# A change to a kernel

A Trainium2 kernel in Tile. Each change is traced through the code before it is run; then its result is given, and at the end why.

## The inputs

From the reference program:

~~~python
D_MODEL = 1024
BATCH = 1
SEQ = 512
DEPTH = 2
N_MIXERS = 2
CHUNK = 64
A_HEADS = 8
A_DK = 128
A_DV = 128
A_CONV = 5
A_W = A_HEADS * A_DK
A_VW = A_HEADS * A_DV
A_CONV_CH = 2 * A_W + A_VW
A_IN = 2 * A_W + 2 * A_VW + 4 * A_HEADS
B_HEADS = 4
B_DK = 128
B_DV = 256
B_RANK = 16
B_TAU = 16.0
B_KW = B_HEADS * B_DK
B_VW = B_HEADS * B_DV
B_IN = 2 * B_KW + 2 * B_VW + 2 * B_RANK
D_FF = 4 * D_MODEL
DEEPNORM_ALPHA = (2 * DEPTH) ** 0.25
DEEPNORM_BETA = (8 * DEPTH) ** -0.25
LN_EPS = 1e-5
RMS_EPS = 1e-6
N_A_LAYERS = (DEPTH + 1) // 2
N_B_LAYERS = DEPTH // 2
kernel_name = "hybrid_gdn_gla_deepnorm_encoder"
F32 = jnp.float32
_drawn_inputs = setup_inputs
def setup_inputs(seed: int = 0) -> dict:
    key = jax.random.key(seed)
    ks = jax.random.split(key, 20)
    nrm = jax.random.normal
    x = nrm(ks[0], (BATCH, SEQ, D_MODEL), F32)
    a_w_in = nrm(ks[1], (N_A_LAYERS, D_MODEL, A_IN), F32) * D_MODEL ** -0.5
    a_conv = nrm(ks[2], (N_A_LAYERS, A_CONV, A_CONV_CH), F32) * A_CONV ** -0.5
    a_alog = jnp.log(jax.random.uniform(ks[3], (N_A_LAYERS, 2, A_HEADS), F32, 1.0, 16.0))
    dt = jnp.exp(jax.random.uniform(ks[4], (N_A_LAYERS, 2, A_HEADS), F32, math.log(1e-3), math.log(1e-1)))
    a_dt_bias = dt + jnp.log(-jnp.expm1(-dt))
    a_norm_g = 1.0 + 0.02 * nrm(ks[5], (N_A_LAYERS, A_DV), F32)
    a_w_out = nrm(ks[6], (N_A_LAYERS, A_VW, D_MODEL), F32) * (A_VW ** -0.5 * DEEPNORM_BETA)
    b_w_in = nrm(ks[7], (N_B_LAYERS, D_MODEL, B_IN), F32) * D_MODEL ** -0.5
    b_gate_w2 = nrm(ks[8], (N_B_LAYERS, 2, B_RANK, B_KW), F32) * B_RANK ** -0.5
    b_gate_b = 0.1 * nrm(ks[9], (N_B_LAYERS, 2, B_KW), F32)
    b_norm_g = 1.0 + 0.02 * nrm(ks[10], (N_B_LAYERS, B_DV), F32)
    b_w_out = nrm(ks[11], (N_B_LAYERS, B_VW, D_MODEL), F32) * (B_VW ** -0.5 * DEEPNORM_BETA)
    ln1_g = 1.0 + 0.02 * nrm(ks[12], (DEPTH, D_MODEL), F32)
    ln1_b = 0.02 * nrm(ks[13], (DEPTH, D_MODEL), F32)
    mlp_w1 = nrm(ks[14], (DEPTH, D_MODEL, D_FF), F32) * D_MODEL ** -0.5
    mlp_w2 = nrm(ks[15], (DEPTH, D_FF, D_MODEL), F32) * (D_FF ** -0.5 * DEEPNORM_BETA)
    ln2_g = 1.0 + 0.02 * nrm(ks[16], (DEPTH, D_MODEL), F32)
    ln2_b = 0.02 * nrm(ks[17], (DEPTH, D_MODEL), F32)
    return {"x": x, "a_w_in": a_w_in, "a_conv": a_conv, "a_alog": a_alog, "a_dt_bias": a_dt_bias,
            "a_norm_g": a_norm_g, "a_w_out": a_w_out, "b_w_in": b_w_in, "b_gate_w2": b_gate_w2,
            "b_gate_b": b_gate_b, "b_norm_g": b_norm_g, "b_w_out": b_w_out, "ln1_g": ln1_g,
            "ln1_b": ln1_b, "mlp_w1": mlp_w1, "mlp_w2": mlp_w2, "ln2_g": ln2_g, "ln2_b": ln2_b}
def setup_inputs(seed=0):
    import zlib
    import numpy as np
    out = dict(_drawn_inputs(seed))
    spreads = {}
    factors = {'a_norm_g': 8.0, 'b_gate_b': 6.308, 'b_norm_g': 8.0}
    for name, (base, spread) in spreads.items():
        noise = np.random.default_rng([zlib.crc32(name.encode()), seed]).standard_normal(out[name].shape)
        drawn = base * np.exp(spread * noise) if base else spread * noise
        out[name] = __import__('jax').numpy.asarray(drawn.astype(out[name].dtype))
    for name, factor in factors.items():
        out[name] = (out[name] * factor).astype(out[name].dtype)
    return out
~~~

## The kernel

This version passes the check below. Parts that the changes do not touch are left out, as marked.

~~~python
import contextlib
import math
import numpy as np
import concourse.bass as bass
from concourse import mybir
from concourse.masks import make_identity
F32 = mybir.dt.float32
F32R = mybir.dt.float32r
BF16 = mybir.dt.bfloat16
F16 = mybir.dt.float16
AF = mybir.ActivationFunctionType
ALU = mybir.AluOpType
AX = mybir.AxisListType
PSUM = bass.MemoryType.PSUM
P = 128
S = 512
D = 1024
KT = D // P
NT = S // P
# ... lines 20 to 23 left out
class Ctx:
    def __init__(self, tc, nc, pools):
        self.tc, self.nc = tc, nc
        self.const, self.big, self.wst, self.whl, self.small = pools
# ... lines 28 to 30 left out
        self.xth = self.xtl = self.xt = None
# ... lines 32 to 34 left out
    def dma(self, out, in_):
        self.dma_i += 1
        eng = self.nc.sync
        eng.dma_start(out, in_)
    def exp_ln_after(self, ins):
        with self.tc.issue_after(ins.ins):
            self.nc.scalar.preload_act_table_set("natural_log_exp_and_others")
# ... lines 42 to 49 left out
        last = traced[-1]
# ... lines 51 to 63 left out
            self.psum = {tag: es.enter_context(self.tc.tile_pool(name="ps" + tag, bufs=n, space=PSUM))
                         for tag, n in bufs.items()}
            yield
    def bank(self, shape, dt, name, tag):
        return self.psum[tag].tile(list(shape), dt, name=name, tag=tag)
    def split(self, src, shape, pool=None):
        nc = self.nc
        if pool is None:
            hi = self.whl.tile(shape, F32R, name="wh", tag="wh")
            lo = self.whl.tile(shape, F32R, name="wl", tag="wl")
        else:
            if len(pool) == 2:
                both = pool[0].tile([P, 4, 512], F32R, name="wb", tag=pool[1], bufs=3)
                hi, lo = both[:, 0:2, :], both[:, 2:4, :]
                nc.scalar.copy(hi, src)
                self.low = nc.vector.tensor_tensor(lo, src, hi.bitcast(F32), ALU.subtract)
                return hi, lo
            pool, hi, lo, bufs = pool
            hi = pool.tile(shape, F32R, name=hi, tag=hi, bufs=bufs)
            lo = pool.tile(shape, F32R, name=lo, tag=lo, bufs=bufs)
        nc.scalar.copy(hi, src)
        self.low = nc.vector.tensor_tensor(lo, src, hi.bitcast(F32), ALU.subtract)
        return hi, lo
    def split_by_dma(self, src, shape):
        nc = self.nc
        hi = self.whl.tile(shape, F32R, name="wh", tag="wh")
        lo = self.whl.tile(shape, F32R, name="wl", tag="wl")
        nc.scalar.copy(hi, src)
        nc.scalar.mul(lo, hi.bitcast(F32), -1.0)
        nc.gpsimd.dma_start(lo, src, accum_op=ALU.add)
        return hi, lo
    def wcols(self, w, c0, n=P, pool=None, by_dma=False):
        st = self.wst.tile([P, KT, n], F32, name="wst", tag="wst")
        self.dma(st, w[:, c0:c0 + n].rearrange("(k p) n -> p k n", p=P))
        return self.split_by_dma(st, [P, KT, n]) if by_dma else self.split(st, [P, KT, n], pool)
    def wrows(self, w, r0, c0, pool=None):
        st = self.wst.tile([P, 2, 512], F32, name="wst", tag="wst")
        self.dma(st, w[r0:r0 + 2 * P, c0:c0 + 512].rearrange("(k p) n -> p k n", p=P))
        return self.split(st, [P, 2, 512], pool)
    def mm3(self, ps, ah, al, bh, bl, start, stop, stick=False, **kw):
        mm = self.nc.tensor.matmul
        mm(ps, ah, bh, start=start, stop=False, **kw)
        with self.tc.high_priority() if stick else contextlib.nullcontext():
            mm(ps, ah, bl, start=False, stop=False, **kw)
            mm(ps, al, bh, start=False, stop=stop, **kw)
# ... lines 109 to 112 left out
        hi = both[:, :, :n * times]
# ... lines 114 to 123 left out
    def proj_cm(self, w, c0, tag, n=P, name="pj", parts=None):
        wh, wl = parts or self.wcols(w, c0, n)
        ps = self.bank([P, S], F32, name=name, tag=tag)
# ... lines 127 to 146 left out
        self.xth = self.big.tile([P, KT, S], F32R, name="xth", tag="xth")
        self.xtl = self.big.tile([P, KT, S], F32R, name="xtl", tag="xtl")
    def xpose(self, t, src, tags=("tp",), qs=(0, 1), warm=None):
# ... lines 150 to 170 left out
        src = self.xt[t]
# ... lines 172 to 178 left out
        st = self.small.tile([P, 2, 6], F32, name="bst", tag="bst1", bufs=3)
# ... lines 180 to 210 left out
    def load_ln(self, g, b, tile, after=None):
# ... lines 212 to 220 left out
    def layernorm(self, z, out, par, last=False, split=1):
        nc = self.nc
        w = 512 // split
        st = self.small.tile([P, 2 * split, 6], F32, name="bst", tag=f"bst{split}", bufs=(4, 3, 2)[split])
# ... lines 225 to 267 left out
    def out_last(self, w, ks, lhs, z, tags, par, homes=None, xtags=("tp",), late=0, room=None):
# ... lines 269 to 273 left out
        def part(t, hf, js):
# ... lines 275 to 279 left out
            for i in js:
                ah, al = lhs(ks[i], sl)
                wh, wl = ws[hf][i // 2]
# ... lines 283 to 303 left out
def mlp(c, w1, w2, g, b, left, before=None, out=None):
    tc, nc = c.tc, c.nc
    V, A, T = nc.vector, nc.scalar, nc.tensor
    G = 4
    GF = FF // G // P
    HF = GF // 2
    HT = S // 2
    with c.banks(pj=2, X=2, Y=2, Z=2), tc.tile_pool(name="mlp", bufs=2) as pool:
# ... lines 312 to 323 left out
        def raw():
            return pool.tile([P, 2, 512], F32, name="w2r", tag="w2r", bufs=8)
        def load(gi, i, j, after=None):
            for q in range(2):
                load_part(gi, i, j, q, after)
        def load_part(gi, i, j, q, after=None):
            blocks[i, j, q] = t = raw()
            r = (gi * GF + i * HF + 2 * q) * P
            ins = nc.sync.dma_start(t, w2[r:r + 2 * P, 512 * j:512 * j + 512].rearrange("(k p) n -> p k n", p=P))
# ... lines 333 to 342 left out
        def combos():
            f = lambda t: t.bitcast(F32)
            tmp = pool.tile([P, 2, HF, HT], F32, name="tx", tag="h", bufs=3)
            u, v = tmp[:, 0], tmp[:, 1]
            a12, a21, a22 = x_block(0, 1), x_block(1, 0), x_block(1, 1)
            op = {1: x_block(0, 0), 2: a12, 4: a22}
            def pair_of(i, src, dst):
                A.copy(dst[0], src)
                V.tensor_tensor(dst[1], src, f(dst[0]), ALU.subtract)
                op[i] = dst
            def diff(out, a, b):
                V.tensor_tensor(out, f(a[0]), f(b[0]), ALU.subtract)
                V.tensor_tensor(out, out, f(a[1]), ALU.add)
                V.tensor_tensor(out, out, f(b[1]), ALU.subtract)
            def neg(out, a, b):
                V.scalar_tensor_tensor(out, a, -1.0, f(b[0]), ALU.mult, ALU.subtract)
                V.tensor_tensor(out, out, f(b[1]), ALU.subtract)
            diff(v, a22, a21)
            yield op
            pair_of(5, v, t_pair(0))
            yield op
            diff(u, op[1], a21)
            yield op
            neg(v, u, a22)
            yield op
            pair_of(6, v, t_pair(1))
            yield op
            if before:
                for t in range(NT):
                    c.affine(t, lnp)
                    yield op
            neg(v, v, a12)
            yield op
            pair_of(3, v, t_pair(2))
            yield op
            while not_done:
                yield op
            pair_of(7, u, a21)
        def urgent():
            return tc.high_priority()
        def pairs(op, hs):
# ... lines 384 to 388 left out
                    raws[n, i] = t = c.wst.tile([P, KT, P], F32, name="wst", tag="wst")
# ... lines 390 to 392 left out
            def half(n, i, k):
                return raws[n, i][:, K * k:K * k + K, :]
            def halves(i, j, t):
                ws[i], ws[j] = [[x[:, K * k:K * k + K, :] for x in t] for k in range(2)]
            def first(n):
# ... lines 398 to 410 left out
            def bank():
                return c.bank([P, S], F32, name="pq", tag="pj")[:, :HT]
# ... lines 413 to 461 left out
        def pair(src, where="ah"):
            return c.split(src, [P, HF, HT], pool=ring(where))
        def add(t, hf, ps, op=ALU.add, cs=slice(0, 512)):
# ... lines 465 to 491 left out
        def seconds(hs, tail):
            seq = [(gi, i) for gi in range(G - 1) for i in (1, 2, 5, 6, 7, 3, 4)]
            left = {}
            def operand(gi, i):
                a11, a12, a21, a22 = quarters(hs[gi])
# ... lines 497 to 517 left out
            for m, (gi, i) in enumerate(seq):
# ... lines 519 to 525 left out
                for u in range(4):
                    q, j = divmod(u, 2)
                    wh, wl = parts[gi, i][q]
                    ah, al = left[gi, i]
                    sl = slice(j * P, (j + 1) * P)
# ... lines 531 to 552 left out
        def last(gi, hs):
            a, ws = {}, {}
            def home(tag, shape):
                if tag == "wst":
                    return c.wst.tile(shape, F32R, name=tag, tag=tag)
# ... lines 558 to 560 left out
            def two(x, shape, hi, lo):
                hi, lo = home(hi, shape), home(lo, shape)
# ... lines 563 to 591 left out
            def part(ps, t, hf, ks, cs=slice(0, 512)):
                sl = slice(t % 2 * P, t % 2 * P + P)
                for k in ks:
                    wh, wl = ws[4 * hf + k // 2]
# ... lines 596 to 599 left out
            for t in range(NT):
                pss = [c.bank([P, 512], F32, name="pl", tag="YZX"[(2 * t + hf) % 3]) for hf in range(2)]
                end = out is not None and t == NT - 1
                for k0 in (0, HF) if t == 0 else (0,):
                    for hf in range(2):
# ... lines 605 to 612 left out
                        else:
                            part(pss[hf], t, hf, range(HF))
                            if hf and out is None:
# ... lines 616 to 619 left out
                c.layernorm(c.xh(t), c.xh(t), par, last=out is not None or t == NT - 1, split=1 + end)
                if end:
                    for hf, q in enumerate((nc.sync, nc.scalar)):
                        q.dma_start(out[t * P:(t + 1) * P, 512 * hf:512 * hf + 512], c.xh(t)[hf])
                elif out is not None:
# ... lines 625 to 628 left out
        if before:
            rows = iter(pool.tile([P, 4, 4, P], F32, name="yt", tag="h", bufs=3)[:, i] for i in range(4))
            c.cols = (c.cols[0], lambda: next(rows))
        between = {}
        for j, t in enumerate(left):
            for q, run in enumerate(c.xposes(t, "Y", "Z")):
                between[(2, 4 * q) if j == len(left) - 1 else (0, 4 + 3 * q)] = run
        with c.in_order(mybir.EngineType.PE), c.in_order(mybir.EngineType.Pool):
            hs = {0: h}
            tail = last(G - 1, hs)
            units = seconds(hs, tail)
            halves = c.proj_halves(specs, between)
            for f, ps in enumerate(halves):
# ... lines 642 to 646 left out
            combo = combos()
            def run(n):
                for _ in range(n):
                    next(combo, None)
            op = next(combo)
# ... lines 652 to 654 left out
            for f in range(4, GF):
                nw = c.wcols(w1, (f + 1) * P) if f + 1 < GF else None
                run(1 if f == 6 else 2)
                done = feature(f, h, w)
                w = nw
                if f in (4, 5):
                    load_part(0, 1, 1, f % 2, done)
                if f == 5:
                    load(0, 1, 0, acts[-1])
                if f == 6:
                    next(units)
                    next(work)
            not_done.clear()
            for _ in combo:
                pass
            with c.in_order(mybir.EngineType.Activation):
                for _ in work:
                    next(units)
                next(units, None)
            par.extend(c.load_ln(g, b, ln_tile(), acts[-1]))
            for _ in tail:
                pass
def load_x(c, x, tags, zero):
    c.new_xt()
    c.new_x()
    for t in range(NT):
        c.dma(c.xt[t], x[t * P:(t + 1) * P, :])
    idle = c.bank([P, S], F32, name="idle", tag="pj")
    def warm(n=1):
        for _ in range(n):
# ... lines 685 to 689 left out
def sel_masks(c, pool, tmp, mark):
# ... lines 691 to 693 left out
    for w in (1, 2, 4, 8, 16, 32, 64, 128):
        f = tmp().rearrange("p (a b) -> p a b", b=w)
        first = nc.gpsimd.memset(f, 1.0)
        if w == 1:
            c.after(first, mark)
# ... lines 699 to 714 left out
B_H, B_DV = 4, 256
class GlaConst:
    def __init__(self, c, pool, gate_b, norm_g, cols, ln):
        self.pool = pool
        self.load = lambda: (c.ln_cols(cols, *ln), self.fetch(c, pool, gate_b, norm_g))
    def fetch(self, c, pool, gate_b, norm_g):
        nc = c.nc
        self.gb = pool.tile([P, 2, B_H], F32, name="gb", bufs=1)
        ins = nc.gpsimd.dma_start(self.gb, gate_b.rearrange("n (h p) -> p n h", p=P), allow_slow_non_contiguous=True)
        c.after(ins, c.low)
        self.ngb = pool.tile([P, 2, B_H], F32, name="ngb", bufs=1)
        nc.gpsimd.tensor_scalar(self.ngb, self.gb, -1.0, None, ALU.mult)
        self.gcol = pool.tile([P, B_DV // P], F32, name="gcol", bufs=1)
        ins = nc.gpsimd.dma_start(self.gcol, norm_g.rearrange("(i p) -> p i", p=P), allow_slow_non_contiguous=True)
        c.after(ins, c.low)
def gla(c, gc, w_in, gate_w2, w_out, cols):
    tc, nc = c.tc, c.nc
    H = B_H
    with c.banks(ac=2, tp=2, X=2, Y=2), tc.tile_pool(name="gla", bufs=2) as pool, \
            tc.tile_pool(name="keep", bufs=1, space=bass.MemoryType.DRAM) as keep:
        o_tiles = {}
        def o_pair(hs):
            if hs not in o_tiles:
                names = (("oth", "otl"), ("c7", "c3"))[hs]
                o_tiles[hs] = [pool.tile([P, KT // 2, S], F32R, name=("oth", "otl")[i], tag=names[i], bufs=1) for i in range(2)]
            return o_tiles[hs]
        gst = c.wst.tile([P, KT, 32], F32, name="gst", tag="wst")
        base = 2 * H * P + 2 * H * B_DV
        c.dma(gst, w_in[:, base:base + 32].rearrange("(k p) n -> p k n", p=P))
        specs = [(c.stack(gst, 3), "gps", "ac")]
        specs += [(c.wcols(w_in, c0), nm, "XY"[nm == "pjk"]) for c0, nm in ((0, "pjq"), (H * P, "pjk"))]
        with c.in_order(mybir.EngineType.PE):
            gps, *qk0 = c.proj_halves(specs, dict(zip(((2, 0), (2, 4)), c.xposes(NT - 1, "tp", "tp"))))
        low = slice(64, 96)
        gl3 = pool.tile([P, S], F32R, name="gl3", tag="gl3", bufs=1)
        nc.scalar.copy(gl3, gps)
        nc.vector.tensor_tensor(gl3[low, :], gps[low, :], gl3[low, :].bitcast(F32), ALU.subtract)
        w2f = c.wst.tile([P, 2, S], F32, name="w2f", tag="wst")
        nc.gpsimd.memset(w2f, 0.0)
        for d in range(2):
            for i in range(4):
                r = 32 * i + 16 * d
                c.dma(w2f[r:r + 16, d, :], gate_w2[d])
        low = slice(32, 64)
        w23 = pool.tile([P, 2, S], F32R, name="w23", tag="w23", bufs=1)
        nc.scalar.copy(w23, w2f)
        nc.vector.tensor_tensor(w23[low], w2f[low], w23[low].bitcast(F32), ALU.subtract)
        g = (gl3, w23, gc.gb, gc.ngb, gc.gcol)
        heads = [GlaHead(c, pool, h, w_in, g, gc.masks, o_pair) for h in range(H)]
        z = []
        kept = keep.tile([S, D], F32, name="kept")
        for t in range(NT):
            c.dma(kept[t * P:(t + 1) * P, :], c.xt[t])
        lhs = lambda k, sl: tuple(t[:, k % 4, sl] for t in o_pair(k // 4))
        early = list(range(KT // 2))
        vr = GlaValues(c, pool, w_in, heads)
        with c.in_order(mybir.EngineType.PE):
            list(heads[0].qk(qk0))
# ... lines 773 to 780 stand in the diff
                c.new_xt()
                for t in range(NT):
                    c.dma(c.xt[t], kept[t * P:(t + 1) * P, :])
                    z.append(c.xh(t))
                yield from c.out_pieces(w_out, early, lhs, z, ("X", "Y"))
            work = stream()
# ... lines 787 to 805 stand in the diff
            behind(99)
        c.new_x()
        return c.out_last(w_out, list(range(KT // 2, KT)), lhs, z, ("X", "Y"), cols,
# ... lines 809 to 826 stand in the diff
        K2, HT = KT // 4, S // 2
# ... lines 828 to 833 stand in the diff
        t = [pool.tile([P, K2, HT], F32, name="ct", tag="qd", bufs=2) for i in range(2)]
        half = lambda x, i: x[:, i * K2:(i + 1) * K2, :]
        def plus(out, x):
            G.dma_start(out, x, accum_op=ALU.add)
        def low_by_dma(lo, hi, src):
            A.mul(lo, f(hi), -1.0)
            plus(lo, src)
        A.mul(n21, f(a21[1]), -1.0)
        V.tensor_tensor(v, f(a22[0]), f(a21[0]), ALU.subtract)
        plus(v, f(a22[1]))
        plus(v, n21)
        yield
        V.tensor_tensor(u, f(a11[0]), f(a21[0]), ALU.subtract)
        plus(u, f(a11[1]))
        plus(u, n21)
        A.mul(n22, f(a22[1]), -1.0)
        yield
        op[5] = [c.big.tile([P, KT // 2, HT], F32R, name="cb", tag=n) for n in ("xt0", "xt1")]
        A.copy(op[5][0], v)
        V.tensor_tensor(op[5][1], v, f(op[5][0]), ALU.subtract)
        yield
        op[6] = [c.big.tile([P, KT // 2, HT], F32R, name="cb", tag=n) for n in ("xt2", "xt3")]
        for k in range(2):
            V.scalar_tensor_tensor(t[k], half(u, k), -1.0, f(half(a22[0], k)), ALU.mult, ALU.subtract)
            plus(t[k], half(n22, k))
        for k in range(2):
            A.mul(n12[k], f(half(a12[1], k)), -1.0)
        yield
        for k in range(2):
            hi, lo = [half(x, k) for x in op[6]]
            A.copy(hi, t[k])
            low_by_dma(lo, hi, t[k])
        yield
        home = [pool.tile([P, KT // 2, S], F32R, name=n, tag=n, bufs=1) for n in ("c7", "c3")]
        op[7], op[3] = [[whole(x, i) for i in range(2)] for x in home]
        A.copy(op[7][0], u)
        low_by_dma(op[7][1], op[7][0], u)
        yield
        for k in range(2):
            V.scalar_tensor_tensor(t[k], t[k], -1.0, f(half(a12[0], k)), ALU.mult, ALU.subtract)
            plus(t[k], n12[k])
        yield
        for k in range(2):
            hi, lo = [half(x, k) for x in op[3]]
# ... lines 878 to 889 stand in the diff
        def fetch(t, i, j, q, add):
            rows = slice((4 * i + 2 * q) * P, (4 * i + 2 * q + 2) * P)
            v0 = 2 * B_H * P + (h + j) * B_DV
            for n, c0 in enumerate((v0, v0 + B_H * B_DV)):
                dst = t[:, :, n * B_DV:(n + 1) * B_DV]
                src = self.w_in[rows, c0:c0 + B_DV].rearrange("(k p) n -> p k n", p=P)
                if add:
                    G.dma_start(dst, src, accum_op=ALU.add)
# ... lines 898 to 924 stand in the diff
            if i == 1:
                X = [c.bank([P, 2 * B_DV], F32, name="pjv", tag="X") for _ in range(2)]
            elif i in (2, 5):
                Y = [c.bank([P, 2 * B_DV], F32, name="pjv", tag="Y") for _ in range(2)]
            bk = Y if i in (2, 5, 3) else X
            for un in range(4):
                q, j = divmod(un, 2)
                if nx and j == 0:
                    split(nx, q)
                    nn = {2: 6, 5: 7, 6: 4, 7: 3}.get(nx if nx != 2 else None)
                    if i == 1:
                        pass
                    if nx == 5:
                        load(6, q)
                        load(7, q)
                    elif nx == 6:
                        load(4, q)
                    elif nx == 7:
                        load(3, q)
                if j == 1:
                    next(first, None)
                wh, wl = ws[i, q]
                ah, al = self.op[i]
                sl = slice(j * P, (j + 1) * P)
                for k in (2 * q, 2 * q + 1):
                    c.mm3(bk[j], ah[:, k, sl], al[:, k, sl], wh[:, k % 2, :], wl[:, k % 2, :],
                          i in (1, 2, 5) and k == 0, k == 3, skip_group_check=True)
                if q:
                    with c.tc.high_priority():
                        if i == 1:
                            A.copy(vs[0][:, j, :], X[j])
                        elif i == 2:
                            V.tensor_tensor(vs[0][:, j, :], vs[0][:, j, :], Y[j], ALU.add)
                        elif i == 5:
                            A.mul(vs[1][:, 2 + j, :], Y[j], -1.0)
                        elif i == 6:
                            A.mul(vs[1][:, j, :], X[j], -1.0)
                        elif i == 7:
                            V.tensor_tensor(vs[1][:, 2 + j, :], vs[1][:, 2 + j, :], X[j], ALU.subtract)
                        elif i == 4:
                            A.copy(vs[0][:, 2 + j, :], X[j])
                        else:
                            V.tensor_tensor(vs[1][:, j, :], vs[1][:, j, :], Y[j], ALU.subtract)
                if i == order[-1] and un == 3:
                    for x in vs:
                        last = A.activation(x[:, :, B_DV:], x[:, :, B_DV:], AF.Silu)
                    c.exp_ln_after(last)
                yield
class GlaHead:
    def __init__(self, c, pool, h, w_in, consts, masks, o_pair):
        self.c, self.pool, self.h, self.w_in = c, pool, h, w_in
        self.consts, self.masks, self.o_pair = consts, masks, o_pair
    def t2(self, name, bufs=2):
        return self.pool.tile([P, S], F32, name=name, tag=name, bufs=bufs)
    def gates(self, d):
        c, h = self.c, self.h
        V, A = c.nc.vector, c.nc.scalar
        gl3, w23, gb, ngb, _ = self.consts
        if d == 0:
            self.F = self.pool.tile([P, 2, S], F32, name="F", tag="F", bufs=2)
        ps = c.bank([P, S], F32, name="lg", tag="tp")
        c.nc.tensor.matmul(ps, w23[:, d, h * P:(h + 1) * P], gl3, start=True, stop=True)
        e = self.t2("ge", 1)
        A.activation(e, ps, AF.Abs, bias=gb[:, d, h:h + 1])
        A.activation(e, e, AF.Exp, scale=-1.0)
        A.activation(e, e, AF.Ln, bias=1.0)
        r = self.t2("gr", 1)
        A.activation(r, ps, AF.Relu, bias=ngb[:, d, h:h + 1], scale=-1.0)
        V.tensor_tensor(r, r, e, ALU.add)
        A.activation(self.F[:, 1 - d, :], r, AF.Exp, scale=-1.0 / 16.0)
    def qk(self, ps=None):
        c, h = self.c, self.h
        A = c.nc.scalar
        self.q, self.k = self.t2("q"), self.t2("k")
        for i, (t, nm) in enumerate(((self.q, "pjq"), (self.k, "pjk"))):
            if ps is None:
                wh, wl = c.wcols(self.w_in, (i * B_H + h) * P, by_dma=False)
                bk = c.bank([P, S], F32, name=nm, tag="XY"[i])
                for k in range(KT):
                    c.mm3(bk, wh[:, k, :], wl[:, k, :], c.xth[:, k, :], c.xtl[:, k, :], k == 0, k == KT - 1)
                    if k % 2:
                        if k == KT - 1:
# ... lines 1007 to 1010 left out
    def keep(self, i, t, ps):
        if i == 0:
            self.c.nc.scalar.mul(t, ps, float(P) ** -0.5)
        else:
            self.c.nc.scalar.copy(t, ps)
    def levels(self):
        c, pool, q, k = self.c, self.pool, self.q, self.k
        V, A, T = c.nc.vector, c.nc.scalar, c.nc.tensor
        t2 = self.t2
        F = self.F
# ... lines 1021 to 1028 left out
        def score(kh, qh):
            ps = c.bank([P, NT, P], F32, name="scp", tag="ac")
            for n in range(NT):
                sl = slice(n * P, (n + 1) * P)
                T.matmul(ps[:, n, :], kh[:, sl], qh[:, sl], start=True, stop=True)
# ... lines 1034 to 1037 left out
        A.mul(k2, k, 2.0)
        s = 1
        while s < P:
            qh = t2("qh")
            V.tensor_tensor(blk(qh, s), blk(q, s), diag(F, s), ALU.mult)
# ... lines 1043 to 1048 left out
            def bc(i, half, idx):
                return blk(F[:, i, :], s)[:, :, half, idx:idx + 1].to_broadcast([P, nb, s])
            for i in range(2):
                e = blk(E[:, i, :], s)[:, :, i, :]
                if s == 1:
                    A.copy(e, bc(1 - i, 1 - i, 0))
                else:
                    V.tensor_tensor(e, e, bc(1 - i, 1 - i, (1 - i) * (s - 1)), ALU.mult)
            a = F[:, 0, :]
            x = bass.AP(a.tensor, a.offset + s, [list(a.ap[0]), [2 * s, nb], [S - 1, 2], [0, s]])
            V.tensor_tensor(diag(F, s), diag(F, s), x, ALU.mult)
            yield s
            ps = score(kh, qh)
            if s == 1:
                A.copy(sc, ps)
                V.copy_predicated(sc, bm(0), score(k2, q))
            elif s < FREE:
                V.copy_predicated(sc, bm(s), ps)
            else:
                for a in range(0, P, s):
# ... lines 1069 to 1075 stand in the diff
        t2 = self.t2
        F, E = self.F, self.E
        kd, qd = [], []
        for d in range(2):
            x = t2(("ge", "gr")[d], 1)
            V.tensor_tensor(x, k, E[:, d, :], ALU.mult)
            kd.append(x)
        for d in range(2):
            x = t2("qd")
            V.tensor_tensor(x, q, F[:, 1 - d, :], ALU.mult)
# ... lines 1086 to 1092 stand in the diff
            o = pool.tile([P, NT, P], F32, name=f"kdt{d}", tag=f"kdt{d}", bufs=1)
            A.copy(o, ps)
            kt.append(o)
        states = [{}, {}]
        cur = [None, None]
# ... lines 1098 to 1104 stand in the diff
                nw = pool.tile([P, B_DV], F32, name=f"st{d}", tag=f"st{d}", bufs=3)
                if cur[d] is None:
                    A.copy(nw, ps)
                else:
                    tot = F[:, 1, n * P + P - 1:n * P + P] if d == 0 else F[:, 0, n * P:n * P + 1]
                    V.scalar_tensor_tensor(nw, cur[d], tot, ps, ALU.mult, ALU.add)
                states[d][n + 1 - 2 * d] = cur[d] = nw
# ... lines 1112 to 1120 stand in the diff
            for i, (l, r) in enumerate(mm):
                T.matmul(ops, l, r, start=i == 0, stop=i == len(mm) - 1)
            o = pool.tile([P, B_DV], F32, name="o", tag="o", bufs=4)
            A.copy(o, ops)
            A.activation(ops, o, AF.Square, accum_out=self.ss[:, n:n + 1])
            self.ob[n] = o
    def norm(self):
        c, h = self.c, self.h
        V, A, T = c.nc.vector, c.nc.scalar, c.nc.tensor
        gcol = self.consts[-1]
        rs = c.small.tile([P, NT], F32, name="rs", tag="rs")
        c.rsqrt(rs, self.ss, NT, 1.0 / B_DV, RMS_EPS)
        for n, o in self.ob.items():
            V.scalar_tensor_tensor(o, o, rs[:, n:n + 1], self.vs[:, n, B_DV:], ALU.mult, ALU.mult)
        for i in range(2):
# ... lines 1136 to 1138 left out
            hi, lo = [t[:, 2 * h % 4 + i, :].rearrange("p (n t) -> p n t", n=NT) for t in self.o_pair(h // 2)]
            A.mul(hi, ps, gcol[:, i:i + 1])
            V.scalar_tensor_tensor(lo, ps, gcol[:, i:i + 1], hi.bitcast(F32), ALU.mult, ALU.subtract)
A_H = 8
NEG = -1e30
class GdnConst:
    def __init__(self, c, pool, pz, w_in, a_log, dt_bias, conv_w, norm_g, behind):
        self.c, self.pool = c, pool
        nc = c.nc
        G, V = nc.gpsimd, nc.vector
# ... lines 1149 to 1157 left out
        with c.in_order(mybir.EngineType.Pool):
            self.gates(w_in, a_log, dt_bias, conv_w, norm_g, behind)
            self.masks()
    def tri(self, t, d, strict, keep, drop):
        G = self.c.nc.gpsimd
        first = G.memset(t, keep)
        G.affine_select(out=t, in_=t, compare_op=ALU.is_gt if strict else ALU.is_ge, fill=drop, base=0,
                        pattern=[[1 - 2 * d, P]], channel_multiplier=2 * d - 1)
        return first
    def masks(self):
        c, pool = self.c, self.pool
        G = c.nc.gpsimd
        self.idb = pool.tile([P, P], BF16, name="idb", bufs=1)
        G.tensor_copy(self.idb, c.ident)
        self.idh = pool.tile([P, P], F16, name="idh", bufs=1)
        G.tensor_copy(self.idh, c.ident)
        self.mi = [pool.tile([P, P], BF16, name=f"mi{d}", bufs=1) for d in range(2)]
        for d in range(2):
            t = pool.tile([P, P], F32, name="tri", tag="sn", bufs=10)
            self.tri(t, d, False, 0.0, NEG)
            G.tensor_copy(self.mi[d], t)
        self.nd = pool.tile([P, P], F16, name="nd", bufs=1)
        G.tensor_scalar(self.nd, c.ident, -1.0, 1.0, ALU.mult, ALU.add)
# ... lines 1181 to 1184 left out
        for w in (4, 8, 16, 32, 64):
            f = pool.tile([P, P], F32, name="blk", tag="sn", bufs=10)
            G.memset(f, 1.0)
            fv = f.rearrange("p (a b) -> p a b", b=w)
            G.affine_select(out=fv, in_=fv, compare_op=ALU.is_ge, fill=0.0, base=0,
                            pattern=[[-w, P // w], [0, w]], channel_multiplier=1)
            G.affine_select(out=fv, in_=fv, compare_op=ALU.is_ge, fill=0.0, base=w - 1,
                            pattern=[[w, P // w], [0, w]], channel_multiplier=-1)
            if w == 4:
                G.tensor_copy(self.same4, f)
                G.tensor_tensor(self.nd4, f, c.ident, ALU.subtract)
            else:
                m = pool.tile([P, NT, P], F16, name=f"off{w // 2}", bufs=1)
                G.tensor_tensor(m, f.unsqueeze(1).to_broadcast([P, NT, P]), prev.unsqueeze(1).to_broadcast([P, NT, P]),
# ... lines 1199 to 1202 left out
        G.tensor_copy(ic, c.ident.rearrange("p (b c) -> p b c", c=4))
        n = P // 4
        while n > 1:
            n //= 2
            G.tensor_tensor(ic[:, :n, :], ic[:, :n, :], ic[:, n:2 * n, :], ALU.add)
        self.ic = pool.tile([P, 4], F16, name="icc", bufs=1)
        G.tensor_copy(self.ic, ic[:, 0, :])
        sf = pool.tile([6, 2, P], F32, name="self", tag="E", bufs=2)
        G.memset(sf, 0.0)
        for s in range(3):
            G.affine_select(out=sf, in_=sf, compare_op=ALU.not_equal, fill=1.0, base=-2 * s,
                            pattern=[[-1, 2], [0, P]], channel_multiplier=1)
        self.sel = pool.tile([6, 2, P], BF16, name="sel", bufs=1)
        G.tensor_copy(self.sel, sf)
    def gates(self, w_in, a_log, dt_bias, conv_w, norm_g, behind):
        c, pool = self.c, self.pool
        nc = c.nc
        G, V = nc.gpsimd, nc.vector
        M = 4 * A_H
# ... lines 1222 to 1227 left out
        st = c.wst.tile([P, KT, M], F32, name="bst", tag="wst")
        b0 = 4 * A_H * P
        c.dma(st, w_in[:, b0:b0 + M].rearrange("(k p) n -> p k n", p=P))
        cw = pool.tile([120, P], F32, name="cw0", tag="sn", bufs=10)
        c.after(G.dma_start(cw, conv_w.rearrange("k (t p) -> (k t) p", p=P)), c.marks[1])
        G.dma_start(bia, dt_bias.rearrange("d h -> (d h)").partition_broadcast(P))
        G.dma_start(coef[:, H2:], a_log.rearrange("d h -> (d h)").partition_broadcast(P))
        G.dma_start(self.ng, norm_g.unsqueeze(1), allow_slow_non_contiguous=True)
        with c.tc.issue_after(behind.ins):
            ws = c.stack(st, 1)
            k0 = c.wcols(w_in, A_H * P)
            nc.scalar.activation(coef[:, H2:], coef[:, H2:], AF.Exp)
        V.memset(coef[:, :H2], 1.0)
        c.after(self.tri(self.cum[0], 0, False, 1.0, 0.0), c.low)
# ... lines 1242 to 1249 left out
        nc.scalar.copy(yr, ps[:2 * M, :])
# ... lines 1251 to 1275 left out
        self.last = V.tensor_tensor(y, y, bc(coef, M), ALU.mult)
        self.lnb = y[:, :, 0:H2].rearrange("p n (d h) -> p n d h", d=2)
        gps = c.bank([P, 4, NT, 8], F32, name="gcp", tag="ac")
        for d in range(2):
            src = y[:, :, 16 + 8 * d:24 + 8 * d]
# ... lines 1281 to 1283 left out
        self.tot = pool.tile([P, NT, 2, 8], F32, name="tot", bufs=1)
# ... lines 1285 to 1289 left out
def gdn(c, w_in, conv_w, a_log, dt_bias, norm_g, w_out, ln_g, ln_b, x, gc):
    tc, nc = c.tc, c.nc
    with c.banks(ch=2, pj=3, tp=1, ac=2), tc.tile_pool(name="gdn", bufs=1) as pool:
# ... lines 1293 to 1296 left out
        last = load_x(c, x, ("ac", "ch", "tp"), pz[64])
        g = GdnConst(c, pool, pz, w_in, a_log, dt_bias, conv_w, norm_g, last)
        hi = [c.big.tile([P, 2, S], F32R, name=f"oh{t}", tag=f"xt{t}") for t in range(NT)]
        lo = [pool.tile([P, S], F32R, name="ol", tag="ol", bufs=A_H) for h in range(A_H)]
        heads = [GdnHead(c, pool, g, h, w_in, hi[h // 2][:, h % 2, :], lo[h]) for h in range(A_H)]
# ... lines 1302 to 1318 left out
        T = 41
# ... lines 1320 to 1356 left out
class GdnHead:
    def __init__(self, c, pool, g, h, w_in, ohi, olo):
        self.c, self.pool, self.g, self.h, self.w_in, self.ohi, self.olo = c, pool, g, h, w_in, ohi, olo
    def t2(self, name, bufs, dt=F32):
# ... lines 1361 to 1363 left out
    def bank(self, name, dt=F32, shape=(P, NT, P), tag="ac"):
        return self.c.bank(shape, dt, name, tag)
# ... lines 1366 to 1369 left out
    def conv(self, a, ps, ci):
        V, A, g = self.c.nc.vector, self.c.nc.scalar, self.g
        A.mul(a, ps, g.cw[:, 2, ci:ci + 1])
        for k in (0, 1, 3, 4):
            d = k - 2
            lo, hi = max(0, -d), S - max(0, d)
            V.scalar_tensor_tensor(a[:, lo:hi], ps[:, lo + d:hi + d], g.cw[:, k, ci:ci + 1], a[:, lo:hi],
                                   ALU.mult, ALU.add)
    def project(self, done):
        c, pool, g, h = self.c, self.pool, self.g, self.h
        A = c.nc.scalar
# ... lines 1381 to 1385 left out
        for i, ci in enumerate((A_H + h, h, 2 * A_H + h, 3 * A_H + h)):
            if h == 0 and i == 0:
                ps = g.k0
            else:
                wh, wl = c.wcols(self.w_in, ci * P)
# ... lines 1391 to 1408 left out
    def rows(self, done):
        c, pool, g, h = self.c, self.pool, self.g, self.h
        V, A, T = c.nc.vector, c.nc.scalar, c.nc.tensor
# ... lines 1412 to 1427 left out
        A.activation(lnr, ssp, AF.Ln, bias=g.eps[:, 0:1])
        rw = c.small.tile([P, NT, 2], F32, name="rw", tag="rw")
        c0 = c.small.tile([P, NT, 2], F32, name="c0", tag="c0")
# ... lines 1431 to 1450 left out
        A.activation(self.heps, self.heps, AF.Exp, bias=g.eps[:, 1:2])
        self.ew = c.small.tile([P, NT, 2], F32, name="neg", tag="neg")
# ... lines 1453 to 1458 left out
    def solve(self, done):
        c, pool, g, h = self.c, self.pool, self.g, self.h
        V, A, T, G = c.nc.vector, c.nc.scalar, c.nc.tensor, c.nc.gpsimd
# ... lines 1462 to 1476 left out
        eps, self.qd = [], []
# ... lines 1478 to 1490 left out
        for d, ps in enumerate(eps):
# ... lines 1492 to 1523 left out
        def half(t, s, i):
            v = t.rearrange("p (d n) (b two s) -> p d (n b) two s", d=2, two=2, s=s)
            a, b = v[:, 0:1, :, i, :], v[:, 1:2, :, 1 - i, :]
            layout = [list(q) for q in a.ap]
            layout[1] = [b.offset - a.offset, 2]
            return bass.AP(a.tensor, a.offset, layout)
# ... lines 1530 to 1556 left out
        ps = prod(ath, dd, 64, 0)
# ... lines 1558 to 1560 left out
        ps = prod(xd, pd, 64, 0)
# ... lines 1562 to 1596 left out
        ps = self.bank("ktp", tag="tp")
# ... lines 1598 to 1603 left out
    def recur(self, done):
        c, pool, g, h = self.c, self.pool, self.g, self.h
        V, A, T = c.nc.vector, c.nc.scalar, c.nc.tensor
        yield "solve", h
        yield 0.0, 1.0
        states, vns = self.states, self.vns = [{}, {}], [{}, {}]
        cur = [None, None]
# ... lines 1611 to 1662 left out
        states, vns = self.states, self.vns
# ... lines 1664 to 1672 left out
    def finish(self, done):
# ... lines 1674 to 1677 left out
        V, A, T = c.nc.vector, c.nc.scalar, c.nc.tensor
# ... lines 1679 to 1728 left out
~~~

## The check

Each version is built for the chip and then run in the instruction-level simulator with its race detector on. The run must end, and the outputs must be finite and agree with the reference within bounds. A version can fail by a data race, a semaphore race, a deadlock, NaN or inf, wrong values, a read of memory that it has not written, or a refusal by the build. The simulator fills memory that was never written with NaN and refuses most reads of bytes that still belong to an earlier tile. Tile gives a tile its slot at its first write; tiles of one tag take their slots in the order in which the code first writes them, while other ready work may be reordered; a deadlock over slots is found when the kernel is built.

## Change 1, to the kernel above

~~~diff
--- before.py
+++ after.py
@@ -773,8 +773,9 @@
             heads[0].gates(0)
             heads[0].gates(1)
             def stream():
-                yield from vr.products(0)
+                yield from vr.plain(0)
                 yield from heads[1].qk()
+                yield from vr.plain(1)
                 yield from heads[2].qk()
                 yield from vr.products(2)
                 yield from heads[3].qk()
@@ -787,19 +788,30 @@
             def behind(n):
                 for _ in range(n):
                     next(work, None)
+            vr.heads[0].vs = None
+            combos = vr.combos()
             level = heads[0].levels()
             next(level)
-            behind(10)
+            behind(8)
             after = None
             for h in range(H):
                 for s in level:
-                    behind(FILL[h].get(s, 3))
-                    if s == 8 and after:
+                    behind(FILL[h].get(s, 0))
+                    if h == 0:
+                        next(combos, None)
+                        next(combos, None)
+                    if s == NORM_AT and after:
                         after()
                     if s in (16, 32) and h + 1 < H:
                         heads[h + 1].gates(s // 32)
                 level = heads[h + 1].levels() if h + 1 < H else iter(())
-                heads[h].states(behind, level)
+                steps = iter(STEPS[h])
+                def beside():
+                    units, levels = next(steps)
+                    behind(units)
+                    for _ in range(levels):
+                        next(level, None)
+                heads[h].states(beside)
                 after = heads[h].norm
             behind(2)
             after()
@@ -809,18 +821,20 @@
                           [None, (pool, "vs"), (pool, "F", "F", 2), (pool, "vs")], late=2,
                           room=lambda: pool.tile([P, 4, P], F32, name="yt", tag="kh", bufs=2))
 FREE = 32
-FILL = [{2:2,4:4,8:4,16:4,32:4,64:4},{4:2,8:2,16:2,32:2,64:2},{4:3,8:3,16:4,32:4,64:4},{4:2,8:2,16:2,32:2,64:2}]
+FILL = [{2:0,4:4,8:3,16:3,32:3,64:3},{4:4,8:3,16:3,32:3,64:3},{4:4,8:3,16:3,32:3,64:3},{4:3,8:2,16:2,32:2,64:2}]
+STEPS = [[(1,0)]*5+[(1,1)]*2+[(1,0)]]*4
+NORM_AT = 8
 class GlaValues:
-    ORDER = (1, 2, 5, 6, 7, 4, 3)
+    ORDER = (1,2,5,6,7,4,3)
     BY_DMA = ()
-    STEPS = {1: ((0, 0),), 5: ((0, 1),), 6: ((1, 1),), 4: ((1, 0),), 2: ((1, 0),), 7: ((0, 1), (1, 1)), 3: ((1, 1),)}
+    STEPS = {1: ((0, 0),), 5: ((0, 0), (0, 1)), 6: ((1, 1),), 4: ((1, 0),), 2: ((1, 0),), 7: ((0, 1), (1, 1)), 3: ((1, 1),)}
     def __init__(self, c, pool, w_in, heads):
         self.c, self.pool, self.w_in, self.heads = c, pool, w_in, heads
         self.op = {}
     def block(self, i, j):
         hk, ht = KT // 2, S // 2
         return tuple(t[:, hk * j:hk * j + hk, ht * i:ht * i + ht] for t in (self.c.xth, self.c.xtl))
-    def combos(self, spare, out):
+    def combos(self):
         c, pool, op = self.c, self.pool, self.op
         V, A, G = c.nc.vector, c.nc.scalar, c.nc.gpsimd
         f = lambda t: t.bitcast(F32)
@@ -828,6 +842,7 @@
         a11, a12, a21, a22 = [self.block(i, j) for i in range(2) for j in range(2)]
         op.update({1: a11, 2: a12, 4: a22})
         whole = lambda t, i: t[:, 2 * i:2 * i + 2, :].rearrange("p a (b t) -> p (a b) t", b=2)
+        spare, out = [pool.tile([P, NT, 2 * B_DV], F32, name="vs", tag="vs", bufs=3) for i in range(2)]
         n21, n22 = whole(spare, 0), whole(spare, 1)
         u, v = whole(out, 0), whole(out, 1)
         n12 = [pool.tile([P, K2, HT], F32, name="cn", tag=f"kdt{i}", bufs=1) for i in range(2)]
@@ -878,12 +893,36 @@
             A.copy(hi, t[k])
             low_by_dma(lo, hi, t[k])
         yield
+    def plain(self, h):
+        c, pool = self.c, self.pool
+        A = c.nc.scalar
+        v0 = 2 * B_H * P + h * B_DV
+        vs = self.heads[h].vs = pool.tile([P, NT, 2 * B_DV], F32, name="vs", tag="vs", bufs=3)
+        ps = None
+        for q in range(KT // 2):
+            st = c.wst.tile([P, 2, 2 * B_DV], F32, name="wst", tag="wst")
+            rows = slice(2 * q * P, 2 * (q + 1) * P)
+            for i, c0 in enumerate((v0, v0 + B_H * B_DV)):
+                c.dma(st[:, :, i * B_DV:(i + 1) * B_DV], self.w_in[rows, c0:c0 + B_DV].rearrange("(k p) n -> p k n", p=P))
+            wh, wl = c.split(st, [P, 2, 2 * B_DV])
+            if ps is None:
+                ps = [c.bank([P, 2 * B_DV], F32, name="pjv", tag="XY"[t // 2]) for t in range(NT)]
+            for t in range(NT):
+                sl = slice(t * P, (t + 1) * P)
+                for j in range(2):
+                    k = 2 * q + j
+                    c.mm3(ps[t], c.xth[:, k, sl], c.xtl[:, k, sl], wh[:, j, :], wl[:, j, :], k == 0, k == KT - 1)
+                if q == KT // 2 - 1:
+                    A.copy(vs[:, t, :B_DV], ps[t][:, :B_DV])
+                    last = A.activation(vs[:, t, B_DV:], ps[t][:, B_DV:], AF.Silu)
+                    if t == NT - 1:
+                        c.exp_ln_after(last)
+                yield
     def products(self, h):
         c, pool = self.c, self.pool
         V, A, G = c.nc.vector, c.nc.scalar, c.nc.gpsimd
         heads = self.heads[h:h + 2]
-        spare = pool.tile([P, NT, 2 * B_DV], F32, name="vs", tag="vs", bufs=3) if h == 0 else None
-        for x in heads[::-1 if h else 1]:
+        for x in heads:
             x.vs = pool.tile([P, NT, 2 * B_DV], F32, name="vs", tag="vs", bufs=3)
         vs = [x.vs for x in heads]
         raw, ws = {}, {}
@@ -898,27 +937,25 @@
                 else:
                     c.dma(dst, src)
         def load(i, q):
-            if i in (5, 6, 4):
-                t = raw[1, q]
-            elif i == 1:
+            if i in (6, 4):
+                t = raw[5, q]
+            elif i == 5:
                 t = pool.tile([P, 2, 2 * B_DV], F32, name="ch", tag="ch", bufs=2)
             else:
                 t = c.wst.tile([P, 2, 2 * B_DV], F32, name="wst", tag="wst")
             for n, b in enumerate(self.STEPS[i]):
-                fetch(t, *b, q, n > 0 or i in (5, 6, 4))
+                fetch(t, *b, q, n > 0 or i in (6, 4))
             raw[i, q] = t
         def split(i, q):
             t = raw[i, q]
             ws[i, q] = c.split_by_dma(t, [P, 2, 2 * B_DV]) if i in self.BY_DMA else c.split(t, [P, 2, 2 * B_DV])
-        first = self.combos(spare, vs[1]) if h == 0 else iter(())
+        first = iter(())
         order = self.ORDER
-        for q in range(2):
-            load(1, q)
-        for q in range(2):
-            load(2, q)
+        for i in (1, 5, 2):
+            for q in range(2):
+                load(i, q)
         for q in range(2):
             split(1, q)
-            load(5, q)
         next(first, None)
         for m, i in enumerate(order):
             nx = order[m + 1] if m + 1 < len(order) else None
@@ -1069,7 +1106,7 @@
                     b = a ^ s
                     A.copy(sc[a:a + s, :, b:b + s], ps[a:a + s, :, b:b + s])
             s *= 2
-    def states(self, behind, level):
+    def states(self, beside):
         c, pool, q, k, sc = self.c, self.pool, self.q, self.k, self.sc
         v = self.vs[:, :, :B_DV]
         V, A, T = c.nc.vector, c.nc.scalar, c.nc.tensor
@@ -1086,7 +1123,7 @@
             qd.append(x)
         kt = []
         for d in range(2):
-            behind(1)
+            beside()
             ps = c.bank([P, NT, P], F32, name="kdp", tag="tp")
             for n in range(NT):
                 T.transpose(ps[:, n, :], kd[d][:, n * P:(n + 1) * P], c.ident)
@@ -1098,7 +1135,7 @@
         for i in range(NT - 1):
             for d in range(2):
                 if i < 2 and d == 0:
-                    behind(1)
+                    beside()
                 n = i if d == 0 else NT - 1 - i
                 ps = c.bank([P, B_DV], F32, name="stp", tag=("ac", "tp")[d])
                 T.matmul(ps, kt[d][:, n, :], v[:, n, :], start=True, stop=True)
@@ -1112,9 +1149,7 @@
         self.ss = c.small.tile([P, NT], F32, name="ss", tag="ss")
         self.ob = {}
         for n in (1, 2, 0, 3):
-            behind(1)
-            if n != 1 and n != 3:
-                next(level, None)
+            beside()
             sl = slice(n * P, (n + 1) * P)
             ops = c.bank([P, B_DV], F32, name="op", tag=("ac", "tp")[n % 2])
             mm = [(sc[:, n, :], v[:, n, :])] + [(qd[d][:, sl], states[d][n]) for d in range(2) if n in states[d]]
~~~

### Trace

1. Hunks in order.
   - Stream: `plain(0)` replaces `products(0)`, and `plain(1)` goes in after `heads[1].qk()`.
   - Driver: `behind(8)`, two `next(combos)` per level of head 0, and `states(beside)` paced by `STEPS`.
   - Constants: `FILL`, `STEPS`, `NORM_AT`, and the product steps for block 5.
   - `combos()` allocates its own `spare` and `out` (tag `vs`, 3 slots).
   - New `plain`: `wst` staging, four banks (X, Y), and a `vs` tile.
   - `products`: the staged tile of tag `ch` is now allocated for block 5 instead of block 1; loads go in the order 1, 5, 2.
   - `states`: its eight `behind(1)` calls become `beside()`.

2. Units yielded per generator.
   - `plain` yields inside `for t in range(NT)` inside `for q in range(KT // 2)`: 4 x 4 = 16.
   - `products` yields once per `un`: 7 x 4 = 28.
   - `qk` runs k = 0..7 with `if k % 2:` for each of q and k, so 4 + 4 = 8 units. Lines 1007 to 1010 are left out, but the printed condition allows a pause only at odd k.
   - Cumulative ends: plain(0) 16, qk(1) 24, plain(1) 40, qk(2) 48, products(2) 76, qk(3) 84.

3. `plain` arithmetic. Trip q=0 stages rows 0..255, with the value columns in 0..255 and the gate columns in 256..511 of a [P,2,512] tile. Trip q=3 stages rows 768..1023. Start is set at k=0 only and stop at k=7 only. Each t has a [P,512] fp32 output, exactly one 2 KiB bank, and t=0,1 take X while t=2,3 take Y. No two accumulation groups share a bank, so `first_mm` of one cannot clear the other, as the Trainium skill's PSUM page describes. At q=3 ScalarE copies the values out and applies Silu to the gates, both legal PSUM reads into SBUF. Every column of `vs` gets written.

4. Do the three `vs` slots suffice for head 0? Combos first writes `out` and `spare` at s=2. plain(0) writes its `vs` at units 13 to 16, for three tiles in all. Combos has eight printed yields and gets two nexts per level. It therefore ends at s=16 (`u` is last read before yield 6, `n22` before yield 4). That closes for head 1.

5. Tags borrowed by combos: `kdt0`, `kdt1` and `qd`. Their last reads come by s=16, while `states` of head 0 first writes those tags after s=64. The `xt0`..`xt3` tiles are taken after the copies into `kept` are written in the code, and `new_xt` comes only after qk(3). `c7` and `c3` are read by products(2) up to unit 76, and o_pair(1) is written in norm(2), at s=8 of head 3. No cycle appears there.

6. Products after the reorder. Block 5 fetches (0,0), then adds (0,1). Block 6 adds (1,1) into `raw[5, q]`, and block 4 adds (1,0) into the same tile. These are the sums the old code built in `raw[1, q]`. `load(6, q)` follows `split(5, q)`, so the tile is read before it is added to. `raw[5, q]` exists before block 6 asks for it. GpSimd issues the accumulates, which the Trainium skill's DMA page requires. Values hold.

7. Pacing of head 0. `behind(8)` gives 8. `FILL[0]` adds 0+4+3+3+3+3 = 16, giving 24. `states` calls `beside` 2 times in the `kdp` loop, 2 times for i=0,1, and 4 times in the output loop. That is 8 calls against 8 entries of `STEPS[0]`, so no StopIteration. plain(0) ended at 16, so `self.vs` is set. The level is advanced at calls 6 and 7, at units 30 and 31. Head 1's q and k ended at 24, so they exist.

8. Pacing of head 1. Levels 1 and 2 are consumed, so the loop runs s=4..64: 4+3+3+3+3 = 16, from 32 to 48. plain(1) ended at 40, before `states` reads `vs`. Calls 6 and 7 fall at units 54 and 55, and qk(2) ended at 48. This head also closes.

9. Pacing of head 2. From 56 another 16 gives 72. Is head 2's value half ready? Products start at unit 49. Block 1 covers 49 to 52, 2 to 56, 5 to 60, 6 to 64, 7 to 68, 4 to 72 and 3 to 76. Head 2 values come from blocks 1 and 2 (rows t=0,1) and block 4 (t=2,3), all done at 72. Block 3 changes only `vs[1]`, and the Silu at unit 76 touches the gate half, read later in `norm`. The value read closes, with nothing to spare.

10. Is head 3's q/k ready when its level starts? In `states` of head 2, `beside` calls 1 to 5 reach unit 77, and call 6 reaches unit 78 and then runs `next(level, None)` because `STEPS[2]` holds (1,1) there. qk(3) occupies 77 to 84. Unit 77 runs `self.q, self.k = self.t2("q"), self.t2("k")` and k=0,1 of the q projection; unit 78 runs k=2,3. The write of q by `keep` belongs to k=7, unit 80. The write of k is at unit 84.

11. What does the first advance of `heads[3].levels()` touch? `A.mul(k2, k, 2.0)` reads all of k. Then, before the first `yield s`, `V.tensor_tensor(blk(qh, s), blk(q, s), diag(F, s), ALU.mult)` reads q. F was made by `gates` at s=16 and 32 of head 2, so F is fine. Neither q nor k of head 3 has had a write traced. The names bind to the new tiles, so this is no attribute error.

12. Can Tile order the read behind the later write? Dependencies follow the traced order, so `keep` at unit 84 becomes a write after that read, never its producer. A slot comes only with a first write, and none precedes the read. Call 7 (unit 79) runs s=2, again before q is kept at 80.

13. Cross-check against the earlier pacing: 10+22+8+10+8+18 = 76 before `states` of head 2, call 6 at 82, and the old stream ended qk(3) at 28+8+8+28+8 = 80. The counting rule fits the passing version with two units to spare. The new version is six units short.

14. Ranking: the read of head 3's unwritten k is fixed by trace order and met on every schedule. The slot and value questions closed. The forecast is a read of a tile nobody has written, reported as an unwritten or foreign-bytes read; a refusal in another form by the builder is the lesser possibility.

Verdict before the run: it reads memory that it has not written, or goes out of bounds (chance of passing: 4 in 100).

### Result

The version read memory that it had not written, or went out of bounds.

~~~text
RuntimeError: Attempt to read data for sbuf tensor q_10617 (id: 1392) accessed memory that's potentially conflicting with
  - q_9484 (line 1015, 
~~~

## Trying a fix

Steps 10 to 13 found this: head 3's levels start at stream unit 78, while `qk` keeps q at 80 and k at 84. The message names `q_10617`, an unwritten q. It is cut after `q_9484 (line 1015,`. The repair must supply six more units before that call.

~~~diff
--- before.py
+++ after.py
@@ -822,5 +822,5 @@
                           room=lambda: pool.tile([P, 4, P], F32, name="yt", tag="kh", bufs=2))
 FREE = 32
-FILL = [{2:0,4:4,8:3,16:3,32:3,64:3},{4:4,8:3,16:3,32:3,64:3},{4:4,8:3,16:3,32:3,64:3},{4:3,8:2,16:2,32:2,64:2}]
+FILL = [{2:0,4:4,8:3,16:3,32:3,64:3},{4:4,8:3,16:3,32:3,64:3},{4:5,8:5,16:5,32:5,64:4},{4:3,8:2,16:2,32:2,64:2}]
 STEPS = [[(1,0)]*5+[(1,1)]*2+[(1,0)]]*4
 NORM_AT = 8
~~~

`FILL[2]` now sums to 24, so `states` of head 2 starts at unit 80 and call 6 reaches 86, two past the end of `qk(3)` at 84. `products(2)` ends at 76, before its values are read. `new_xt` now starts at call 5, as in the passing version. Heads 0 and 1 keep their pacing. What remains is a slot or value fault in the rest of the change that the first error hid. Chance of passing: 82 in 100.

The patched version passed the check.

The run confirms that the longer `FILL[2]` cures the read; the patched version was not run on a chip. The count needs six units and the patch adds eight, so two are margin. The whole change stays; only `FILL[2]` differs, which also puts head 3 eight units further along the stream. A larger count in place of `behind(8)` would add the units too, but it would shift the stream under every head. The cause gives units 80 and 84 for q and k as settled, though the `keep` call stands in left-out lines.

## Why change 1 failed

The deciding rule is that a tile's producer must stand before its reader in the traced order; a write traced later cannot supply an earlier read, whatever the schedule. Before the change, only the hand-set unit counts kept this order. A chip would be harmed too, since nothing puts the projection before the read, so the levels would use stale data (not run).

The trace in hindsight. Steps 10 to 12 decided it; step 13's six units short recounts as 84 - 78.

Step 9 is false in "with nothing to spare". Head 2's values finish at unit 72, but the first read of `v` follows the third `beside`, at 75, so three units remain.

Step 14 ranks head 3's unwritten k first; the message names q. Both reads are there, and step 11 names both.

Steps 2 and 10 rest partly on left-out lines for the yields and the `keep` call of `qk`. The pass with call 6 at 86 agrees with the count but does not fix the end at 84.

The patched version keeps head 0's pacing, `combos` and the reordered `products` as the change wrote them, so its pass bears out the conclusions of steps 4 to 6.

To carry over. When generators are re-paced by hand-written unit tables, add up the units for every head and compare each consumer's first read with the unit that finishes writing what it reads. Include the last head: here the q and k of heads 1 and 2 each had six units to spare, and those of head 3, behind the 28 units of `products(2)`, were six short.
